# A change to a kernel

A Trainium2 kernel in raw Bass. Each change is traced through the code before it is run; then its result is given, and at the end why.

## The inputs

From the reference program:

~~~python
D_MODEL = 1024
BATCH = 1
SEQ = 512
DEPTH = 1
HEAD_DIM = 64
D_ATTN = D_MODEL // 2
D_RWKV = D_MODEL - D_ATTN
D_MIX = D_ATTN + D_RWKV
N_ATTN_HEADS = D_ATTN // HEAD_DIM
N_RWKV_HEADS = D_RWKV // HEAD_DIM
DILATED_BRANCHES = ((128, 1), (512, 4), (2048, 16))
Q_BLOCK = 128
LORA_DECAY = 32
LORA_AAA = 32
LORA_MV = 32
LORA_GATE = 96
D_FF = 4 * D_MODEL
NORM_EPS = 1e-6
GN_EPS = 64e-5
N_SHIFT = 3 * D_RWKV + LORA_DECAY + LORA_AAA + LORA_GATE
N_COLS_FIRST = 3 * D_ATTN + N_SHIFT
N_COLS_REST = N_COLS_FIRST + LORA_MV
N_ATTN_HEADS_2 = 8
ATTN_WIDTH = N_ATTN_HEADS_2 * HEAD_DIM
POOL_WIDTH = D_MODEL - ATTN_WIDTH
POOL_WINDOWS = (2, 4, 8, 16)
N_POOL_GROUPS = len(POOL_WINDOWS)
POOL_GROUP = POOL_WIDTH // N_POOL_GROUPS
IN_WIDTH = 3 * ATTN_WIDTH + POOL_WIDTH
MOBA_BLOCK = 256
MOBA_TOPK = 3
QUERY_CHUNK = 32
D_FF_2 = 4 * D_MODEL
EPS = 1e-6
_drawn_inputs = setup_inputs
def setup_inputs(seed=0):
    out = dict(first_inputs(seed))
    for name, value in second_inputs(seed + 1).items():
        if name != "x":
            out[name + "_2"] = value
    return out
def setup_inputs(seed=0):
    import zlib
    import numpy as np
    out = dict(_drawn_inputs(seed))
    spreads = {}
    factors = {'decay_up': 4.921,
     'aaa_a0': 3.62,
     'gn_w': 3.133,
     'gn_b': 8.0,
     'norm_mix_2': 7.107,
     'pool_scale_2': 21.851,
     'norm_mlp_2': 19.055,
     'norm_final_2': 7.401}
    for name, (base, spread) in spreads.items():
        noise = np.random.default_rng([zlib.crc32(name.encode()), seed]).standard_normal(out[name].shape)
        drawn = base * np.exp(spread * noise) if base else spread * noise
        out[name] = __import__('jax').numpy.asarray(drawn.astype(out[name].dtype))
    for name, factor in factors.items():
        out[name] = (out[name] * factor).astype(out[name].dtype)
    return out
~~~

## The kernel

This version passes the check below. Parts that the changes do not touch are left out, as marked.

~~~python
from contextlib import ExitStack
import numpy as np
import concourse.bass as bass
from concourse import mybir
F32 = mybir.dt.float32
F32R = mybir.dt.float32r
I32 = mybir.dt.int32
ALU = mybir.AluOpType
ACT = mybir.ActivationFunctionType
AX = mybir.AxisListType.X
P = 128
S = 512
TT = S // P
D = 1024
KT = D // P
H = 8
N = 64
HP = H // 2
F = 4 * D
HT = F // 2 // P
QT = D // P
KH = KT // 2
CH = 64
NB = S // P
GW = 256
# ... lines 26 to 43 left out
LEVELS = (2, 4, 8, 16, 32)
def program(nc, a, out):
    with ExitStack() as ctx:
        def sem(name):
            return ctx.enter_context(nc.semaphore(name))
        def held(stack):
            return lambda name, shape, dt=F32: stack.enter_context(nc.sbuf_tensor(name, shape, dt))
# ... lines 51 to 53 left out
        xn = sb("xn", [P, TT, D])
# ... lines 55 to 73 left out
        ones64 = sb("ones64", [P, P])
        centre = sb("centre", [P, P])
        rstd = sb("rstd", [P, S])
# ... lines 77 to 82 stand in the diff
        eps = sb("eps", [P, 3])
        qkscale = sb("qkscale", [P, 2])
        mhalf = sb("mhalf", [P, H])
        with ExitStack() as s:
            r = held(s)
            dt_hi = r("dt_hi", [P, 2, KH, GW], F32R)
        tmp = sb("tmp", [P, 4, S])
# ... lines 90 to 97 left out
        with ExitStack() as s:
            r = held(s)
            LA, KA, KG, Vb, Rm = [], [], [], [], []
# ... lines 101 to 108 left out
        with ExitStack() as s:
            r = held(s)
            a_hi = r("a_hi", [P, QT, S], F32R)
            a_lo = r("a_lo", [P, QT, S], F32R)
# ... lines 113 to 115 left out
            D2 = r("D2", [P, KH, GW])
# ... lines 117 to 131 left out
        with ExitStack() as s:
# ... lines 133 to 140 left out
            identc = r("identc", [P, CH])
# ... lines 142 to 200 left out
        D1 = hn_odd[:, :].rearrange("q (k n) -> q k n", n=GW)
# ... lines 202 to 208 left out
        Mt = tmp[:, 2:4, :].rearrange("q s (h n) -> q s h n", n=CH)
        Tm, Qm = (hsq[:, n, :].rearrange("q (h n) -> q h n", n=CH) for n in range(2))
        yc = rstd[:, :].rearrange("q (h n) -> q h n", n=N)
        first_LA = hn_odd[:, :].rearrange("q (e p a t) -> q e p a t", e=2, p=HP, a=2)
        LA = [first_LA, LA[1], LA[0], LA[1]]
        KA = [first_KA, KA[1], KA[0], KA[1]]
        Rm = [rstd[:, :].rearrange("q (h t) -> q h t", t=CH), Rm[1], Rm[0], Rm[1]]
        ps = ctx.enter_context(nc.psum_tensor("ps", [P, 8, S], F32))
# ... lines 217 to 219 left out
        names = (
            "consts_built", "eps_built", "row_loaded", "gain_spread", "page_loaded", "page_turned", "par_ready", "lora_loaded", "wpool_loaded",
            "gain_loaded", "part_squared", "pre_ready", "sd_ready", "x_rows_ready", "hn_ready", "rows_turned", "slot_free",
            "yg_ready", "hhi_ready", "third_hi", "third_lo",
            "hlo_ready", "w_hi_ready", "w_lo_ready", "mm_done", "tile_evacuated", "shifted", "squared", "square_f32",
            "lora_act", "lora_hi", "lora_lo", "lora_mm", "lora_evacuated", "kk_sq", "kk_ss", "kk_norm",
# ... lines 226 to 232 stand in the diff
            "pv_done", "o1_ready", "o_sd", "o_scaled", "o_turned", "mix_f32", "window_ready", "pooled",
            "wb_hi", "wb_lo", "half_hi", "half_lo", "d_hi", "s_sum", "u_ready", "c_added", "a_ready", "t_sum", "t_pool", "t_hi", "t_lo",
            "dt_sum", "dt_upper", "dt_lower", "d_sum", "db_hi", "db_lo",
            "last_added", "last_square", "last_inverse", "last_rows", "out_ready", "stored",
        )
        sm = {n: sem(n) for n in names}
        w_in = [sem("w_in_even"), sem("w_in_odd")]
# ... lines 240 to 253 left out
        T_LORA, T_RKV, T_QK1, T_V1, T_OUT1, T_FFN1 = 0, 2, 14, 22, 26, 34
        G_U2, G_IN2, G_OUT2, G_FFN2 = 49, 51, 57, 61
        T_U2, T_IN2, T_OUT2, T_FFN2 = 98, 102, 114, 122
# ... lines 257 to 264 left out
        A11, A12, SUM2, SUM1, SUM3, SUM4, A22 = range(7)
        def seven(q):
            return range(4 if q else 0)
        def seventh(b, q, u):
            return 12 * b + 4 * (q - 1) + u
# ... lines 270 to 276 stand in the diff
            return (2 * g + 5 * sum(group(b, q, u) < g for b in range(2) for q in range(4) for u in seven(q))
                    + 3 * sum(group(1, q, 7) < g for q in range(3)))
        def block_free(b, q, u, n):
            g = group(b, q, u)
            if u == 0 and b == 1:
                return done(g - 2) + {A11: SUM3, A12: SUM3, SUM2: SUM4, SUM1: SUM4, SUM3: A22, SUM4: A22, A22: SUM1}[n] + 1
            if u == 0:
                return done(g - 1 if n < SUM3 else g)
            return done(g - 1) + (0 if n == A22 else n + 1)
        def blocks(w, u, n, count=1):
            at_ = (n + (u % 2 if n == A22 else 0) + 4) % 8 * S
            return by_rows(w[:, at_:at_ + count * S])
        def block_at(b, q, u, n):
            order = (A11, SUM2, SUM1, A22, SUM4) if u == 0 else (A22, A11, SUM2, SUM1, SUM4)
# ... lines 291 to 296 stand in the diff
        def down_raw(q, part):
            j, k = divmod(part, 2)
            return w_raw[:, group(1, q, 6 + j) % 2, k::2, :]
        def down_at(q, n):
            return 5 * q + (A11, SUM2, SUM1, SUM3, SUM4).index(n) + 1
# ... lines 302 to 315 left out
        def cols_of(g):
            return slice(g * GW, (g + 1) * GW)
        def landed(g):
            twice = (G_IN2 + n for n, (kind, p) in enumerate(IN2) if kind == "qk")
            return 16 * (g // 2 + 1 + sum(t <= g and t % 2 == g % 2 for t in twice))
# ... lines 321 to 332 left out
        def _(sp):
            def load(g, src, i=None, per=0, n=GW):
                if not (i is None and g < 2):
                    sp.wait_ge(sm["w_lo_ready"], at(g - 1, i, per))
                sp.dma_start(w_raw[:, g % 2, :, 0:n], src.rearrange("(k p) n -> p k n", p=P))\
                    .then_inc(w_in[g % 2], 16)
            def load_x(c):
                sp.dma_start(xn[:, c, :], a["x"][0, rows(c), :]).then_inc(x_in[c], 16)
            def load_gain(dst, src):
                sp.dma_start(dst, src.broadcast_to([P, D])).then_inc(sm["gain_loaded"], 16)
# ... lines 343 to 372 left out
            def load_ffn(b, up, down, gains):
                for q in range(4):
                    g = group(b, q, 0)
                    for u in range(4):
                        if q and u > 1:
                            sp.wait_ge(sm["s_sum"], 4 * seventh(b, q, u - 2) + 4)
                        if u == 0 and q and paired(b, q - 1):
                            sp.wait_ge(sm["d_sum"], 4 * q)
# ... lines 381 to 436 left out
        def _(pe):
# ... lines 438 to 448 left out
                        pe.wait_ge(sm["tile_evacuated"], at(tile + j - 3, i, tper))
# ... lines 450 to 472 left out
                        pe.wait_ge(sm["tile_evacuated"], t - 3)
# ... lines 474 to 494 left out
                        pe.wait_ge(sm["tile_evacuated"], at(tile + b - 3, i, tper))
# ... lines 496 to 513 left out
                        pe.wait_ge(sm["tile_evacuated"], tile + c - 3)
# ... lines 515 to 543 left out
                                pe.wait_ge(sm["tile_evacuated"], t - 3)
# ... lines 545 to 551 left out
            def seven_products(b, q, u):
                g, tile, n = group(b, q, u), tile_at(b, q, u), seventh(b, q, u)
                low, high = slice(0, 2 * P), slice(2 * P, 4 * P)
# ... lines 555 to 557 left out
                def one(x, r, begin):
                    hi, lo = rhs[x]
                    o = region(b, q, u, r)
                    for k in range(KH):
                        whi, wlo = blocks(block_hi, u, x)[:, k, :], blocks(block_lo, u, x)[:, k, :]
                        mm(o, whi, hi[:, k, :], start=begin and k == 0, stop=False, skip_group_check=True)
                        mm(o, whi, lo[:, k, :], start=False, stop=False, skip_group_check=True)
                        m = mm(o, wlo, hi[:, k, :], start=False, stop=k == KH - 1, skip_group_check=True)
                    m.then_inc(sm["mm_done"], 1)
                pe.wait_ge(sm["tile_evacuated"], tile - 3)
# ... lines 568 to 570 left out
                    pe.wait_ge(sm["tile_evacuated"], tile - 2)
                one(A12, 1, True)
                pe.wait_ge(sm["wb_lo"], block_at(b, q, u, SUM2))
# ... lines 574 to 577 left out
                pe.wait_ge(sm["wb_lo"], block_at(b, q, u, SUM1))
                if u == 0:
                    pe.wait_ge(sm["tile_evacuated"], tile - 1)
# ... lines 581 to 584 left out
                pe.wait_ge(sm["wb_lo"], block_at(b, q, u, SUM4))
                if u == 0:
                    pe.wait_ge(sm["tile_evacuated"], tile)
                one(SUM4, 3, True)
                pe.wait_ge(sm["wb_lo"], block_at(b, q, u, A22))
                pe.wait_ge(sm["u_ready"], 3 * n + 3)
                one(A22, 0, False)
            def seven_down(q):
# ... lines 593 to 596 left out
                def one(x, r, begin):
                    o, whi, wlo = ps[:, 4 + r, :], down_block(block_hi, x), down_block(block_lo, x)
                    for half in range(2):
                        columns = slice(half * GW, (half + 1) * GW)
                        for k in range(KH):
                            if x == A11:
                                hi, lo = plain((k, 0), 0, half)
                            elif x == A12:
                                hi, lo = plain((k, 1), 0, half)
                            elif x == SUM4:
                                hi, lo = plain((k, 1), 1, half)
                            else:
                                t = {SUM1: 0, SUM2: 1, SUM3: 2, A22: 3}[x]
                                hi, lo = down_upper_t(t)[:, k, rows(half)], dt_lo[:, t, k, rows(half)]
                            mm(o[:, columns], hi, whi[:, k, :], start=begin and half + k == 0, stop=False, skip_group_check=True)
                            mm(o[:, columns], hi, wlo[:, k, :], start=False, stop=False, skip_group_check=True)
                            m = mm(o[:, columns], lo, whi[:, k, :], start=False, stop=k == KH - 1, skip_group_check=True)
                    m.then_inc(sm["mm_done"], 1)
# ... lines 615 to 618 left out
                pe.wait_ge(sm["db_lo"], down_at(q, SUM2))
                pe.wait_ge(sm["dt_lower"], 4 * q + 4)
                pe.wait_ge(sm["tile_evacuated"], tile + 1)
                one(SUM2, 0, False)
                pe.wait_ge(sm["db_lo"], down_at(q, SUM1))
                one(SUM1, 2, True)
                pe.wait_ge(sm["db_lo"], down_at(q, SUM3))
# ... lines 626 to 634 stand in the diff
                    if q == 0:
                        first_tiles(n, group(b, 0, 0), tile_at(b, 0, 0))
                        for u in (2, 3):
                            t = tile_at(b, 0, u)
                            product(group(b, 0, u), t, [(t + j) % 4 for j in range(2)], 0, h_hi, h_lo,
# ... lines 640 to 644 left out
                    for ks in (range(0, 6), range(6, 8)):
                        pe.wait_ge(sm["squared"], squares + ks[-1] + 1)
                        for c in range(TT):
                            if c % 2 == 0 and ks[0] == 0:
                                pe.wait_ge(sm["tile_evacuated"], tile + c // 2 - 3)
# ... lines 650 to 702 left out
            def norm_sum(p):
                pe.wait_ge(sm["kk_sq"], p + 1)
                mm(ps[:, 7, :], ones64[:, :], hsq[:, 0, :], start=True, stop=True).then_inc(sm["kk_ss"], 1)
            def bonus_sum(p):
                pe.wait_ge(sm["bonus_in"], p + 1)
                mm(ps[:, 6, :], ones64[:, :], tmp[:, 1, :], start=True, stop=True).then_inc(sm["bonus_sum"], 1)
# ... lines 709 to 724 left out
            same_first = ((0, 0), (1, 1), (1, 0), (0, 1))
# ... lines 726 to 751 left out
            def key_values(i):
# ... lines 753 to 757 left out
                for pair in (same_first[0:2], same_first[2:4]):
                    for p in range(HP):
                        for c, e in pair:
                            m = mm(ps[half[c], 2 + e, p * N:(p + 1) * N], KA[i][half[c], e, p, 0, :],
# ... lines 762 to 792 stand in the diff
                                m = mm(o, q, rm, start=True, stop=True)
                m.then_inc(sm["dt_done"], 1)
            def solve(i, b):
                pe.wait_ge(sm["r_final"], i + 1)
                pe.wait_ge(sm["gv_ready"], i + 1)
                for pair in (same_first[0:2], same_first[2:4]):
# ... lines 799 to 963 left out
            pe.wait_ge(sm["tile_evacuated"], T_OUT1)
# ... lines 965 to 1004 left out
                    pe.wait_ge(sm["tile_evacuated"], T_IN2 + 2 * IN2.index(("qk", p)) + 2)
# ... lines 1006 to 1018 left out
                    pe.wait_ge(sm["tile_evacuated"], T_IN2 + 2 * IN2.index(("v", p // 2)) + 2)
# ... lines 1020 to 1048 left out
                    pe.wait_ge(sm["tile_evacuated"], tile + j - 3)
# ... lines 1050 to 1064 left out
                        pe.wait_ge(sm["tile_evacuated"], tile + c // 2 - 3)
# ... lines 1066 to 1097 left out
                    pe.wait_ge(sm["tile_evacuated"], T_OUT2 + c - 3)
# ... lines 1099 to 1123 left out
        def _(act):
            af = nc.scalar.activation
            def split(g, i=None, per=0, n=GW):
                act.wait_ge(w_in[g % 2], at(landed(g), i, 8 * per))
                if not (i is None and g < 2):
                    act.wait_ge(sm["mm_done"], at(done(g - 1), i, 2 * per))
                af(w_hi[:, g % 2, :, 0:n], w_raw[:, g % 2, :, 0:n], ACT.Copy).then_inc(sm["w_hi_ready"], 1)
            def evacuate(g, j, tile, dst, i=None, per=0, func=ACT.Copy, scale=1.0, bank=None):
                act.wait_ge(sm["mm_done"], at(done(g) + j + 1, i, 2 * per))
                af(dst, ps[:, tile % 4 if bank is None else bank, :], func, scale=scale).then_inc(sm["tile_evacuated"], 1)
            def part(src, c, g):
                act.drain()
                af(hn[c % 2][:, 0:src.shape[-1]], src, ACT.Square, accum_out=ssq[:, c, g:g + 1]).then_inc(sm["part_squared"], 1)
# ... lines 1137 to 1147 left out
            def upper(n, c):
                for b in range(2):
                    act.wait_ge(sm["rows_turned"], 8 * n + 2 * c + b + 1)
                    af(h_hi[:, 4 * b:4 * b + 4, rows(c)], by_k(ps[:, 4 + 2 * (c % 2) + b, :]), ACT.Copy).then_inc(sm["hhi_ready"], 1)
# ... lines 1152 to 1156 left out
            def norm_pair(n, g, last, twice):
# ... lines 1158 to 1165 left out
                act.wait_ge(w_in[g % 2], landed(g))
# ... lines 1167 to 1175 left out
                act.wait_ge(w_in[(g + 1) % 2], landed(g + 1))
# ... lines 1177 to 1187 left out
            def upper_a(b, q, u):
                g = group(b, q, u)
                act.wait_ge(w_in[g % 2], landed(g))
                block_upper(b, q, u, A11, w_raw[:, g % 2, :, 0:P], 2).then_inc(sm["wb_hi"], 1)
            def upper_sum(b, q, u, n):
                act.wait_ge(sm["s_sum"], 4 * seventh(b, q, u) + {SUM1: 1, SUM2: 2, SUM3: 3, SUM4: 4}[n])
                src = {SUM1: S1, SUM2: S2, SUM3: raw(group(b, q, u), 2), SUM4: S4}[n]
                block_upper(b, q, u, n, src).then_inc(sm["w_hi_ready" if n == SUM3 else "wb_hi"], 1)
            def upper_a22(b, q, u):
                g = group(b, q, u)
                act.wait_ge(w_in[g % 2], landed(g))
                block_upper(b, q, u, A22, raw(g, 3)).then_inc(sm["wb_hi"], 1)
            def copied(b, q, u, step):
                at_, (product, j, n) = square_at(b, q, u), ((A11, 0, 0), (SUM2, 0, 1), (SUM3, 1, 1))[step]
                act.wait_ge(sm["mm_done"], done(group(b, q, u)) + product + 1)
                act.wait_ge(sm["squared"], at_ + j + 1)
                af(half_slot(b, q, u, j, n), region(b, q, u, 0), ACT.Copy).then_inc(sm["u_ready"], 1)
            def rest(b, q, u):
                act.wait_ge(sm["mm_done"], done(group(b, q, u)) + A22 + 1)
                af(half_slot(b, q, u, 1, 0), region(b, q, u, 0), ACT.Relu)
            def positive(b, q, u, j):
                if j == 0:
                    act.wait_ge(sm["c_added"], 4 * seventh(b, q, u) + 4)
                    o = tmp[:, 2 * (u % 2), :]
                else:
                    o = half_slot(b, q, u, 1, 1)
                af(o, o, ACT.Relu).then_inc(sm["tile_evacuated"], 1)
# ... lines 1215 to 1225 stand in the diff
                    act.wait_ge(w_in[g % 2], landed(g))
                    act.wait_ge(sm["mm_done"], done(g - 1))
                else:
                    act.wait_ge(sm["mm_done"], at_ + {SUM2: 0, SUM1: 0, SUM3: A11 + 1, SUM4: A12 + 1, A22: SUM2 + 1}[n])
                    if n != A22:
                        act.wait_ge(sm["d_sum"], 4 * q + {SUM1: 1, SUM2: 2, SUM3: 3, SUM4: 4}[n])
                src = {A11: down_raw(q, 0), A12: down_raw(q, 1), SUM1: D1[:, :, :], SUM2: D2[:, :, :], SUM3: down_raw(q, 2),
                       SUM4: D4[:, :, :], A22: down_raw(q, 3)}[n]
                af(down_block(block_hi, n), src, ACT.Copy).then_inc(sm["w_hi_ready" if n in (A12, A22) else "db_hi"], 1)
            def upper_down_t(q, n):
                act.wait_ge(sm["dt_sum"], 4 * q + 4)
                af(down_upper_t(n), dt_f32[:, n], ACT.Copy).then_inc(sm["dt_upper"], 1)
            def first_up(b, u, j):
                act.wait_ge(sm["squared"], square_at(b, 0, u) + j + 1)
                evacuate(group(b, 0, u), j, tile_at(b, 0, u) + j, tmp[:, 2 * (u % 2) + j, :], func=ACT.Relu)
            def upper_t(b, n):
# ... lines 1242 to 1246 left out
                af(th[:, (1, 0, 2, 3)[n]], src, ACT.Copy).then_inc(sm["t_hi"], 1)
            def down_upper(g, half):
                act.wait_ge(w_in[g % 2], landed(g))
# ... lines 1250 to 1290 left out
            def ffn(b):
                for u in range(4):
                    if u == 1:
                        g = group(b, 0, 2)
                        act.wait_ge(w_in[g % 2], landed(g))
# ... lines 1296 to 1339 left out
                                act.wait_ge(sm["tile_evacuated"], tile + 2 * c + j + 1)
# ... lines 1341 to 1345 left out
                                    .then_inc(sm["tile_evacuated"], 1)
# ... lines 1347 to 1372 left out
                af(zraw[:, j, 1:S + 1], ps[:, j, :], ACT.Copy).then_inc(sm["tile_evacuated"], 1)
# ... lines 1374 to 1426 left out
            nl = len(LEVELS)
            act.wait_ge(sm["prep_done"], HP + 1)
            act.wait_ge(sm["prep_pool"], HP + 1)
            def pair(b, w):
# ... lines 1431 to 1445 left out
            def key_values(i):
                act.wait_ge(sm["gv_done"], i + 1)
                af(KG[i % 2][:, :, N:2 * N].rearrange("q (e p) n -> q e p n", e=2),
                   pair(2, 256).rearrange("q e (p n) -> q e p n", n=N), ACT.Copy).then_inc(sm["gv_ready"], 1)
# ... lines 1450 to 1460 left out
            def output(i, b):
# ... lines 1462 to 1464 left out
                af(yc[:, :, :].rearrange("q (p e) n -> q e p n", e=2), pair(b, 256).rearrange("q e (p n) -> q e p n", n=N),
                   ACT.Copy).then_inc(sm["yc_ready"], 1)
# ... lines 1467 to 1469 left out
                af(ysq[:, :, :], yc[:, :, :], ACT.Square, scale=N ** -0.5).then_inc(sm["ysq_ready"], 1)
# ... lines 1471 to 1477 left out
            def turned_weights(m):
# ... lines 1479 to 1482 left out
                af(PT1[:, m % 2, 0:w], ps[:, 6, 0:w], ACT.Copy).then_inc(sm["pt_ready"], 1)
# ... lines 1484 to 1491 left out
            def upper_mix(c):
                af(h_hi[:, c, :], qkT[:, c, :], ACT.Copy).then_inc(sm["hhi_ready"], 1)
            def turned_mix(c):
                act.wait_ge(sm["o_turned"], c + 1)
                af(qkT[:, c, :], ps[:, 4 + c % 2, :], ACT.Copy, scale=cols("attn_out_gain", c)).then_inc(sm["mix_f32"], 1)
# ... lines 1497 to 1524 left out
            def natural_v(g, tile):
                for c in range(2):
                    split(g + c + 1)
                    for b in range(2):
# ... lines 1529 to 1532 left out
                        af(Vn[:, 2 * b:2 * b + 2, c * GW:(c + 1) * GW],
                           ps[:, (tile + 2 * c + b) % 4, :].rearrange("p (t n) -> p t n", t=2), ACT.Copy)\
                            .then_inc(sm["tile_evacuated"], 1)
            natural_v(G_V1, T_V1)
            turned_values(0)
# ... lines 1538 to 1547 stand in the diff
                        af(bonus[:, l, :], bonus[:, l, :], ACT.Identity, bias=cols("gn_b", l)).then_inc(sm["gates_folded"], 1)
                turned_keys(i)
            def upper_output(p, columns, blocks):
                act.wait_ge(sm["y_ready"], blocks)
                af(y_hi[:, p, columns], vy[:, p, columns], ACT.Copy).then_inc(sm["hhi_ready"], 1)
# ... lines 1553 to 1568 left out
            def turned_weights2(m):
# ... lines 1570 to 1572 left out
                af(PT2[:, m % 2, 0:w], ps[:, 6, 0:w], ACT.Copy).then_inc(sm["pt_ready"], 1)
            def tick(n):
# ... lines 1575 to 1580 left out
                if n in (12, 20):
                    p = (n - 12) // 8
                    act.wait_ge(sm["pv_done"], 4 * H + TT * (p + 1))
                    af(qkT[:, p, :], ps[:, 7, :], ACT.Copy).then_inc(sm["mix_f32"], 1)
                if n in (33, 34):
                    act.wait_ge(sm["mm_done"], done(G_OUT2))
                    af(h_hi[:, n - 33, :], qkT[:, n - 33, :], ACT.Copy).then_inc(sm["hhi_ready"], 1)
                if n in (36, 44):
                    p = 2 + (n - 36) // 8
                    act.wait_ge(sm["pv_done"], 4 * H + TT * (p + 1))
                    af(h_hi[:, p, :], ps[:, 7, :], ACT.Copy).then_inc(sm["hhi_ready"], 1)
# ... lines 1592 to 1599 left out
                        .then_inc(sm["tile_evacuated"], 1)
            def in_and_attention():
# ... lines 1602 to 1606 left out
                def upper_pooled(g):
                    act.wait_ge(sm["pooled"], g + 1)
                    af(m_hi[:, g, :], ps[:, 6 + g % 2, :], ACT.Copy, scale=cols("pool_scale_2", g)).then_inc(sm["hhi_ready"], 1)
# ... lines 1610 to 1643 left out
                act.wait_ge(sm["tile_evacuated"], tile + c + 1)
# ... lines 1645 to 1653 left out
            act.wait_ge(sm["tile_evacuated"], T_OUT2 + 4)
# ... lines 1655 to 1658 left out
                act.wait_ge(sm["tile_evacuated"], T_OUT2 + 4 + c + 1)
# ... lines 1660 to 1663 left out
                act.wait_ge(sm["tile_evacuated"], tile + c + 1)
# ... lines 1665 to 1671 left out
            act.wait_ge(sm["tile_evacuated"], tile + TT)
# ... lines 1673 to 1678 left out
        def _(dve):
# ... lines 1680 to 1700 left out
            def sums_ready(count, parts):
# ... lines 1702 to 1704 left out
                v.tensor_scalar(pre[:, :], pre[:, :], 1.0 / D, RMS_EPS, ALU.mult, ALU.add).then_inc(sm["pre_ready"], 1)
# ... lines 1706 to 1715 left out
            def norm_twice(n, g, sums, last):
                def residual(c, count):
                    inverse(c, sums + count)
                    v.scalar_tensor_tensor(out=xn[:, c, :], in0=yw[:, c, :], scalar=sd[:, c:c + 1], in1=xn[:, c, :],
                                           op0=ALU.mult, op1=ALU.add).then_inc(sm["x_rows_ready"], 1)
# ... lines 1721 to 1782 left out
            def added(b, q, u, step):
                n, j, half, r = ((A12, 0, 0, 1), (SUM1, 0, 1, 2), (SUM3, 1, 1, 2), (SUM4, 0, 1, 3))[step]
                dve.wait_ge(sm["mm_done"], done(group(b, q, u)) + n + 1)
# ... lines 1786 to 1789 left out
                o = half_slot(b, q, u, j, half)
                v.tensor_tensor(o, o, region(b, q, u, r), ALU.add).then_inc(sm["c_added"], 1)
            def square_low(b, q, u, j):
# ... lines 1793 to 1799 stand in the diff
                    return [(slice(c * P, (c + 1) * P), by_k(ps[:, 4 + 2 * c + k, :])) for c in range(2)]
                for tok, o in banks(1):
                    m = v.tensor_tensor(tf2[:, 0, :, tok], o, h_hi[:, 0:KH, 2 * P + tok.start:2 * P + tok.stop].bitcast(F32),
# ... lines 1803 to 1847 left out
            def lower_down(q, n):
                g = group(1, q, 6)
                if n in (A12, A22):
                    dve.wait_ge(sm["w_hi_ready"], g + (1 if n == A12 else 2))
                else:
                    dve.wait_ge(sm["db_hi"], down_at(q, n))
                src = {A11: down_raw(q, 0), A12: down_raw(q, 1), SUM1: D1[:, :, :], SUM2: D2[:, :, :], SUM3: down_raw(q, 2),
# ... lines 1855 to 1860 stand in the diff
            def add_product(q, x, r, half, j):
                dve.wait_ge(sm["mm_done"], done(group(1, q, 6)) + x + 1)
                o = xn[:, 2 * half:2 * half + 2, cols_of(2 + j)]
                v.tensor_tensor(o, o, two(ps[:, 4 + r, :]), ALU.add).then_inc(sm["tile_evacuated"], 1)
            def seven_down(q, before_last, before_end):
                lower_down(q, SUM2)
                lower_down(q, SUM1)
                add_product(q, A11, 0, 0, 0)
                lower_down(q, SUM3)
                dve.drain()
# ... lines 1871 to 1885 stand in the diff
                o = dst[:, 2 * j:2 * j + 2, columns]
                v.tensor_tensor(o, o, two(ps[:, (tile + j) % 4, :]), ALU.add).then_inc(sm["tile_evacuated"], 1)
            def ffn(b):
                sums_t()
                for u in range(4):
                    if u == 1:
                        g = group(b, 0, 2)
# ... lines 1893 to 1905 left out
                for q in range(4):
# ... lines 1907 to 1913 left out
                    if paired(b, q):
                        lower_down_t(q, 1)
                        lower_down_t(q, 0)
                        add_rows(xn, tile, g, 0, cols_of(0))
                        lower_down_t(q, 2)
                        lower_down_t(q, 3)
# ... lines 1920 to 1927 stand in the diff
                            lower_block(b, q + 1, 0, SUM2)
                            lower_block(b, q + 1, 0, SUM1)
                        seven_down(q, before_last, before_end)
                        continue
                    for c in range(4 if q < 3 else 2):
                        if c == 3:
                            for n in (A11, SUM2, SUM1):
# ... lines 1935 to 1985 left out
            def shift(slot, dst, mu):
                v.tensor_tensor(hn_odd[:, slot * S:(slot + 1) * S], zraw[:, slot, 0:S], zraw[:, slot, 1:S + 1], ALU.subtract)
                dve.drain()
                v.scalar_tensor_tensor(out=dst, in0=hn_odd[:, slot * S:(slot + 1) * S], scalar=mu, in1=zraw[:, slot, 1:S + 1],
                                       op0=ALU.mult, op1=ALU.add).then_inc(sm["shifted"], 1)
# ... lines 1991 to 2007 left out
            def prep_normed(p):
# ... lines 2009 to 2013 left out
                v.tensor_tensor(tmp[:, 2, :], tmp[:, 0, :], nrm, ALU.mult).then_inc(sm["kk_ready"], 1)
            def prep_last(p):
# ... lines 2016 to 2018 left out
                v.tensor_tensor(kap[:, p, :], tmp[:, 2, :], eE, ALU.mult).then_inc(sm["prep_done"], 1)
            def shift_tile(g, j):
                tile = T_RKV + 2 * (g - G_RKV) + j
                dve.wait_ge(sm["tile_evacuated"], tile + 1)
# ... lines 2023 to 2025 left out
                dve.wait_ge(sm["tile_evacuated"], j + 1)
# ... lines 2027 to 2055 left out
            nl = len(LEVELS)
# ... lines 2057 to 2083 left out
            def variance(i):
# ... lines 2085 to 2087 left out
                v.tensor_scalar(var[:, :], var[:, :], GN_EPS, None, ALU.add).then_inc(sm["var_ready"], 1)
# ... lines 2089 to 2159 left out
            biased(0)
            biased(1)
            for i in range(NB):
# ... lines 2163 to 2184 stand in the diff
                    .then_inc(sm["hlo_ready"], 1)
            normalised(NB - 2)
            for c in range(2, HP):
                lower(H_OUT1, c, qkT[:, c, :])
            scaled_output(NB - 2, 7)
            lower_output(1, slice(0, HP), slice(0, 2 * P))
# ... lines 2191 to 2201 left out
            v.tensor_tensor(vy[:, :, rows(3)], ysq[:, :, :].rearrange("q h n -> q (h n)").rearrange("q (p t) -> q p t", t=P),
                            bonus[:, :, rows(3)], ALU.add).then_inc(sm["y_ready"], 1)
# ... lines 2204 to 2240 left out
            def window(g):
                dve.wait_ge(sm["tile_evacuated"], T_U2 + g + 1)
                v.tensor_copy(upad[:, 0, 16:16 + S], uT[:, g, :])
                dve.drain()
                for s in range(g + 1):
                    src, dst = upad[:, s % 2, :], upad[:, (s + 1) % 2, :]
# ... lines 2247 to 2262 left out
                    .then_inc(sm["tile_evacuated"], 1)
# ... lines 2264 to 2271 left out
                    .then_inc(sm["tile_evacuated"], 1)
# ... lines 2273 to 2283 left out
                    .then_inc(sm["tile_evacuated"], 1)
# ... lines 2285 to 2311 left out
                v.tensor_tensor(o, o, ps[:, (T_OUT2 + c) % 4, :], ALU.add).then_inc(sm["tile_evacuated"], 1)
# ... lines 2313 to 2319 left out
                v.tensor_tensor(o, o, ps[:, (T_OUT2 + 4 + c) % 4, :], ALU.add).then_inc(sm["tile_evacuated"], 1)
# ... lines 2321 to 2331 left out
                last_sum(c, slice(2 * GW, 4 * GW)).then_inc(sm["tile_evacuated"], 1)
# ... lines 2333 to 2337 left out
            last_sum(2, slice(2 * GW, 4 * GW)).then_inc(sm["tile_evacuated"], 1)
# ... lines 2339 to 2344 left out
            last_sum(c, slice(3 * GW, 4 * GW), 4).then_inc(sm["tile_evacuated"], 1)
# ... lines 2346 to 2352 left out
        def _(pool):
# ... lines 2354 to 2412 left out
            for p in range(HP):
# ... lines 2414 to 2421 left out
                g_.tensor_tensor(bh[:, p, :], bh[:, p, :], tmp[:, 2, :], ALU.mult).then_inc(sm["prep_pool"], 1)
# ... lines 2423 to 2425 left out
            nl = len(LEVELS)
# ... lines 2427 to 2438 left out
            def first_inverse(i):
# ... lines 2440 to 2444 left out
                g_.tensor_tensor(Rm[i][:, :, :], spread(identc[:, :]), Rm[i][:, :, :], ALU.subtract).then_inc(sm["r0_ready"], 1)
            def level(i, l):
                n = nl * i + l
                if n > 1:
                    pool.wait_ge(sm["q_done"], n - 1)
                g_.tensor_tensor(Mt[:, n % 2, :, :], lower_part(i), spread(lmask[:, l + 1, :]), ALU.mult).then_inc(sm["m_ready"], 1)
# ... lines 2451 to 2453 left out
            def shifted_output(i):
                pool.wait_ge(sm["y_scaled"], i + 1)
                g_.tensor_tensor(vy[:, :, i * P:(i + 1) * P], ysq[:, :, :].rearrange("q h n -> q (h n)").rearrange("q (p t) -> q p t", t=P),
                                 bonus[:, :, i * P:(i + 1) * P], ALU.add).then_inc(sm["y_ready"], 1)
# ... lines 2458 to 2484 left out
            def sums_s(b, q, u):
                g, n = group(b, q, u), seventh(b, q, u)
                pool.wait_ge(w_in[g % 2], landed(g))
                if n:
                    pool.wait_ge(sm["wb_lo"], block_at(*before(b, q, u), SUM1))
                if u == 0 and paired(b, q - 1):
                    pool.wait_ge(sm["db_lo"], down_at(q - 1, SUM1))
                g_.tensor_tensor(S1, raw(g, 2), raw(g, 3), ALU.add).then_inc(sm["s_sum"], 1)
# ... lines 2493 to 2495 left out
            def last_sum(b, q, u):
                g, n = group(b, q, u), seventh(b, q, u)
                if n:
                    pool.wait_ge(sm["wb_lo"], block_at(*before(b, q, u), SUM4))
# ... lines 2500 to 2504 left out
                return (b, q - 1, 3) if q > 1 else (b - 1, 3, 3)
            def sums_dt(q, u):
# ... lines 2507 to 2528 stand in the diff
                g_.tensor_tensor(t3, t3, h_lo[:, 0:KH, 2 * P:4 * P].bitcast(F32), ALU.subtract).then_inc(sm["t_pool"], 1)
                pool.wait_ge(sm["t_sum"], 3 * b + 3)
                g_.tensor_tensor(t4, h_hi[:, KH:KT, 0:2 * P].bitcast(F32), tf1[:, 1], ALU.subtract)
                pool.drain()
                g_.tensor_tensor(t4, t4, h_lo[:, KH:KT, 0:2 * P].bitcast(F32), ALU.add).then_inc(sm["t_pool"], 1)
# ... lines 2534 to 2540 stand in the diff
                    sums_s(b, q, 1)
                    for u in range(4):
                        if u < 3:
# ... lines 2544 to 2554 stand in the diff
                columns = slice(P, 2 * P)
                g_.tensor_tensor(w_lo[:, g % 2, :, columns], w_raw[:, g % 2, :, columns],
                                 w_hi[:, g % 2, :, columns].bitcast(F32), ALU.subtract).then_inc(sm["w_lo_ready"], 1)
            pool.nop().then_inc(sm["squared"], 4)
            other_half(N_FFN1, G_FFN1)
            ffn(0, N_FFN1)
            for j in range(2):
                for u in range(2):
# ... lines 2563 to 2566 left out
                    g_.tensor_tensor(o, o, gpost[:, cols_of(j)].unsqueeze(1).broadcast_to([P, 2, GW]), ALU.mult).then_inc(sm["yg_ready"], 1)
            other_half(N_MIX2, G_U2)
            pool.wait_ge(sm["tile_evacuated"], T_U2 + 1)
# ... lines 2570 to 2599 left out
~~~

## The check

Each version is built for the chip and then run in the instruction-level simulator with its race detector on. The run must end, and the outputs must be finite and agree with the reference within bounds. A version can fail by a data race, a semaphore race, a deadlock, NaN or inf, wrong values, a read of memory that it has not written, or a refusal by the build. The simulator fills memory that was never written with NaN and refuses most reads of bytes that still belong to an earlier tile.

## Change 1, to the kernel above

~~~diff
--- before.py
+++ after.py
@@ -77,6 +77,9 @@
         with ExitStack() as s:
             r = held(s)
             D4 = r("D4", [P, KH, GW])
+        with ExitStack() as s:
+            r = held(s)
+            squares_odd = r("squares_odd", [P, 2, S])
         delta = sb("delta", [P, S])
         lncount = sb("lncount", [P, S])
         hsq = sb("hsq", [P, 2, S])
@@ -226,7 +229,7 @@
             "cum_ready", "lx_ready", "decays_ready", "kk_ready", "prep_pool",
             "bonus_in", "bonus_sum", "prep_done", "gates_folded", "scaled", "la_done", "la_masked", "ka_done", "ka_masked",
             "v_turned", "v_ready", "kap_turned", "kap_ready", "kt_turned", "kt_ready", "bt_turned", "bt_ready",
-            "gv_done", "gv_ready", "r0_ready", "t_ready", "m_ready", "q_done", "q0_ready", "q1_ready", "dt_done",
+            "gv_done", "gv_ready", "r0_ready", "t_ready", "m_ready", "q_done", "q_ready", "dt_done",
             "r_turned", "r_final", "wu_done", "wu_ready", "f_done", "f_ready", "yt_done", "yt_ready", "x_done", "s_ready",
             "y_local", "y_done", "yc_ready", "ysq_ready", "var_ready", "yrs_ready", "yn_ready", "yn_turned", "y_scaled", "y_ready",
             "bias_built", "p_scaled", "s_done", "max_ready", "p_ready", "p_turned", "pt_ready",
@@ -270,7 +273,7 @@
         def group(b, q, u):
             return (G_FFN1, G_FFN2)[b] + 8 * q + u
         def tile_at(b, q, u):
-            return (T_FFN1, T_FFN2)[b] + (16, 20)[b] * q + 2 * u
+            return (T_FFN1, T_FFN2)[b] + (16, 23)[b] * q + 2 * u
         def square_at(b, q, u):
             return 32 * b + 8 * q + 2 * u
         def done(g):
@@ -291,6 +294,8 @@
             return 5 * seventh(b, q, u) + order.index(n) + 1
         def paired(b, q):
             return b == 1 and q < 3
+        def square_slot(b, u, j):
+            return (squares_odd if b and u % 2 else hsq)[:, j, :]
         def down_block(w, n):
             at_ = {A11: 4, A12: 6, SUM2: 0, SUM1: 2, SUM3: 4, SUM4: 6, A22: 0}[n] * S
             return w[:, at_:at_ + 2 * S].rearrange("q (k n) -> q k n", n=GW)
@@ -626,9 +631,10 @@
                 pe.wait_ge(sm["tile_evacuated"], tile + 3)
                 one(SUM3, 0, False)
                 pe.wait_ge(sm["db_lo"], down_at(q, SUM4))
-                one(SUM4, 3, True)
+                pe.wait_ge(sm["tile_evacuated"], tile + 4)
+                one(SUM4, 2, False)
                 pe.wait_ge(sm["w_lo_ready"], g + 2)
-                pe.wait_ge(sm["tile_evacuated"], tile + 6)
+                pe.wait_ge(sm["tile_evacuated"], tile + 5)
                 one(A22, 0, False)
             def ffn(b, n, after_norm):
                 for q in range(4):
@@ -762,31 +768,34 @@
                                    Vb[i % 2][half[c], e * HP + p, :], start=True, stop=True)
                 m.then_inc(sm["gv_done"], 1)
             nl = len(LEVELS)
+            def other(l, c, e):
+                return c ^ e if l else c
+            def tiles(l):
+                return (((0, 0), (1, 0), (0, 1), (1, 1)),) if l else (same_first[0:2], same_first[2:4])
             def double(i, l):
                 n = nl * i + l
                 pe.wait_ge(sm["m_ready"], n + 1)
                 pe.wait_ge(sm["t_ready"], n + 1)
-                for pair in (same_first[0:2], same_first[2:4]):
+                for pair in tiles(l):
                     for p in range(HP):
                         for c, e in pair:
                             h = e * HP + p
-                            m = mm(ps[half[c], e, p * CH:(p + 1) * CH], Mt[half[c], n % 2, h, :], Tm[half[c], h, :],
+                            m = mm(ps[half[other(l, c, e)], e, p * CH:(p + 1) * CH], Mt[half[c], n % 2, h, :], Tm[half[c], h, :],
                                    start=True, stop=True)
                 m.then_inc(sm["q_done"], 1)
             def update(i, l):
                 n = nl * i + l
-                pe.wait_ge(sm["q0_ready"], n + 1)
-                pe.wait_ge(sm["q1_ready"], n + 1)
+                pe.wait_ge(sm["q_ready"], n + 1)
                 if l == 0:
                     pe.wait_ge(sm["r0_ready"], i + 1)
                 else:
                     pe.wait_ge(sm["r_turned"], (nl - 1) * i + l)
-                for pair in (same_first[0:2], same_first[2:4]):
+                for pair in tiles(l):
                     for p in range(HP):
                         for c, e in pair:
-                            h = e * HP + p
-                            q, rm = Qm[half[c], h, :], Rm[i][half[c], h, :]
-                            o = ps[half[c], e, p * CH:(p + 1) * CH]
+                            h, x = e * HP + p, half[other(l, c, e)]
+                            q, rm = Qm[x, h, :], Rm[i][x, h, :]
+                            o = ps[half[c], e, 256 + p * CH:256 + (p + 1) * CH]
                             if l < nl - 1:
                                 m = mm(o, rm, q, start=True, stop=True)
                             else:
@@ -1215,11 +1224,11 @@
             def square_high(b, q, u, j):
                 act.drain()
                 af(a_hi[:, 2 * u + j, :], tmp[:, 2 * (u % 2) + j, :], ACT.Square).then_inc(sm["a_ready"], 1)
-                act.wait_ge(sm["squared"], square_at(b, q, u) + j + 3)
-                summed = 4 * q + u if paired(b, q) else 12
-                if b == 1 and summed:
-                    act.wait_ge(sm["dt_sum"], summed)
-                af(hsq[:, j, :], tmp[:, 2 * (u % 2) + j, :], ACT.Square).then_inc(sm["square_f32"], 1)
+                if b == 1:
+                    act.wait_ge(sm["squared"], square_at(b, q, u) + j + 1)
+                    if 4 * q + u > 1:
+                        act.wait_ge(sm["dt_sum"], min(4 * q + u - 1, 12))
+                    af(square_slot(b, u, j), tmp[:, 2 * (u % 2) + j, :], ACT.Square).then_inc(sm["square_f32"], 1)
             def upper_down(q, n):
                 g, at_ = group(1, q, 6), done(group(1, q, 6))
                 if n in (A11, A12):
@@ -1538,10 +1547,11 @@
             for i in range(NB):
                 for l in range(nl):
                     n = nl * i + l
-                    act.wait_ge(sm["q_done"], n + 1)
-                    af(Qm[:, 0:HP, :], ps[:, 0, 0:256].rearrange("q (p t) -> q p t", t=CH), ACT.Copy).then_inc(sm["q0_ready"], 1)
                     beside(i, 2 * l)
                     attend(2 * n)
+                    act.wait_ge(sm["dt_done"], n + 1)
+                    dst, ready = (Tm, "t_ready") if l < nl - 1 else (Rm[i], "r_final")
+                    af(dst[:, :, :].rearrange("q (e p) t -> q e (p t)", e=2), ps[:, 0:2, 256:512], ACT.Copy).then_inc(sm[ready], 1)
                     beside(i, 2 * l + 1)
                     attend(2 * n + 1)
                     if i == 0 and l < HP:
@@ -1793,7 +1803,7 @@
                 at_ = square_at(b, q, u) + j
                 dve.wait_ge(sm["a_ready"], at_ + 1)
                 dve.wait_ge(sm["square_f32"], at_ + 1)
-                v.tensor_tensor(a_lo[:, 2 * u + j, :], hsq[:, j, :], a_hi[:, 2 * u + j, :].bitcast(F32), ALU.subtract)\
+                v.tensor_tensor(a_lo[:, 2 * u + j, :], square_slot(b, u, j), a_hi[:, 2 * u + j, :].bitcast(F32), ALU.subtract)\
                     .then_inc(sm["squared"], 1)
             def sums_t():
                 def banks(k):
@@ -1855,6 +1865,19 @@
                        SUM4: D4[:, :, :], A22: down_raw(q, 3)}[n]
                 v.tensor_tensor(down_block(block_lo, n), src, down_block(block_hi, n).bitcast(F32), ALU.subtract)\
                     .then_inc(sm["w_lo_ready" if n in (A12, A22) else "db_lo"], 1)
+            def sum_down(q, n):
+                g = group(1, q, 6)
+                if n == SUM1:
+                    dve.wait_ge(w_in[g % 2], landed(g))
+                    dve.wait_ge(w_in[(g + 1) % 2], landed(g + 1))
+                    dve.wait_ge(sm["dt_sum"], 4 * q + 4)
+                if n in (SUM2, SUM4):
+                    dve.drain()
+                dst, x, y, op = {SUM1: (D1[:, :, :], down_raw(q, 2), down_raw(q, 3), ALU.add),
+                                 SUM2: (D2[:, :, :], D1[:, :, :], down_raw(q, 0), ALU.subtract),
+                                 SUM3: (down_raw(q, 2), down_raw(q, 0), down_raw(q, 2), ALU.subtract),
+                                 SUM4: (D4[:, :, :], down_raw(q, 1), D2[:, :, :], ALU.subtract)}[n]
+                v.tensor_tensor(dst, x, y, op).then_inc(sm["d_sum"], 1)
             def lower_down_t(q, n):
                 dve.wait_ge(sm["dt_upper"], 4 * q + (1, 0, 2, 3).index(n) + 1)
                 v.tensor_tensor(dt_lo[:, n], dt_f32[:, n], down_upper_t(n).bitcast(F32), ALU.subtract).then_inc(sm["dt_lower"], 1)
@@ -1871,15 +1894,14 @@
                 add_product(q, A12, 1, 0, 0)
                 lower_down(q, SUM4)
                 add_product(q, SUM2, 0, 1, 0)
-                dve.drain()
-                add_product(q, SUM1, 2, 1, 0)
+                lower_down(q, A22)
                 add_product(q, SUM1, 2, 1, 1)
-                lower_down(q, A22)
+                before_last()
                 dve.drain()
                 add_product(q, SUM3, 0, 1, 1)
-                before_last()
-                add_product(q, SUM4, 3, 1, 0)
+                dve.drain()
                 before_end()
+                add_product(q, SUM4, 2, 1, 0)
                 add_product(q, A22, 0, 0, 1)
             def add_rows(dst, tile, g, j, columns):
                 dve.wait_ge(sm["mm_done"], done(g) + j + 1)
@@ -1920,8 +1942,11 @@
                         add_rows(xn, tile, g, 1, cols_of(0))
                         lower_down(q, A11)
                         lower_down(q, A12)
-                        for j in range(2):
-                            add_rows(xn, tile + 2, g + 1, j, cols_of(1))
+                        sum_down(q, SUM1)
+                        add_rows(xn, tile + 2, g + 1, 0, cols_of(1))
+                        for n in (SUM2, SUM3, SUM4):
+                            sum_down(q, n)
+                        add_rows(xn, tile + 2, g + 1, 1, cols_of(1))
                         def before_last():
                             lower_block(b, q + 1, 0, A11)
                         def before_end():
@@ -2163,22 +2188,20 @@
                 for l in range(nl):
                     n = nl * i + l
                     dve.wait_ge(sm["q_done"], n + 1)
-                    v.tensor_copy(Qm[:, HP:H, :], ps[:, 1, 0:256].rearrange("q (p t) -> q p t", t=CH)).then_inc(sm["q1_ready"], 1)
+                    v.tensor_tensor(Qm[:, :, :].rearrange("q (e p) t -> q e p t", e=2),
+                                    identc[:, :].unsqueeze(1).unsqueeze(1).broadcast_to([P, 2, HP, CH]),
+                                    ps[:, 0:2, 0:256].rearrange("q e (p t) -> q e p t", t=CH), ALU.subtract).then_inc(sm["q_ready"], 1)
                     beside(i, 2 * l)
                     attend(2 * n)
-                    dve.wait_ge(sm["dt_done"], n + 1)
-                    dt = ps[:, 0:2, 0:256]
-                    if l < nl - 1:
-                        t = Tm[:, :, :].rearrange("q (e p) t -> q e (p t)", e=2)
-                        v.tensor_tensor(t, t, dt, ALU.subtract).then_inc(sm["t_ready"], 1)
-                        dve.drain()
-                        v.transpose(Rm[i][:, :, :].rearrange("q h t -> q (h t)"), Tm[:, :, :].rearrange("q h t -> q (h t)"))\
-                            .then_inc(sm["r_turned"], 1)
-                    else:
-                        r = Rm[i][:, :, :].rearrange("q (e p) t -> q e (p t)", e=2)
-                        v.tensor_tensor(r, r, dt, ALU.subtract).then_inc(sm["r_final"], 1)
                     beside(i, 2 * l + 1)
                     attend(2 * n + 1)
+                    if l < nl - 1:
+                        dve.wait_ge(sm["t_ready"], n + 2)
+                        low, high, whole = slice(0, CH), slice(CH, P), slice(0, P)
+                        for dst, src, e in ((whole, whole, 0), (low, high, 1), (high, low, 1)):
+                            m = v.transpose(Rm[i][dst, e * HP:(e + 1) * HP, :].rearrange("q p t -> q (p t)"),
+                                            Tm[src, e * HP:(e + 1) * HP, :].rearrange("q p t -> q (p t)"))
+                        m.then_inc(sm["r_turned"], 1)
             def lower_output(n, p, columns):
                 dve.wait_ge(sm["hhi_ready"], H_OUT1 + HP + n)
                 v.tensor_tensor(y_lo[:, p, columns], vy[:, p, columns], y_hi[:, p, columns].bitcast(F32), ALU.subtract)\
@@ -2507,22 +2530,18 @@
                 pool.wait_ge(sm["square_f32"], square_at(1, q, u) + 2)
                 low, high = slice(0, 2 * P), slice(2 * P, 4 * P)
                 t1, t2, t3, t4 = (dt_f32[:, n, u, :] for n in range(4))
-                g_.tensor_tensor(t1, hsq[:, 0, high], hsq[:, 0, low], ALU.subtract)
-                g_.tensor_tensor(t3, hsq[:, 1, high], hsq[:, 0, high], ALU.subtract)
+                x, y = square_slot(1, u, 0), square_slot(1, u, 1)
+                g_.tensor_tensor(t1, x[:, high], x[:, low], ALU.subtract)
+                g_.tensor_tensor(t3, y[:, high], x[:, high], ALU.subtract)
                 pool.drain()
-                g_.tensor_tensor(t2, hsq[:, 1, high], t1, ALU.subtract)
+                g_.tensor_tensor(t2, y[:, high], t1, ALU.subtract)
                 pool.drain()
-                g_.tensor_tensor(t4, hsq[:, 1, low], t2, ALU.subtract).then_inc(sm["dt_sum"], 1)
-            def sums_down(q):
-                g = group(1, q, 6)
-                pool.wait_ge(w_in[g % 2], landed(g))
-                pool.wait_ge(w_in[(g + 1) % 2], landed(g + 1))
-                g_.tensor_tensor(D1[:, :, :], down_raw(q, 2), down_raw(q, 3), ALU.add).then_inc(sm["d_sum"], 1)
-                pool.drain()
-                g_.tensor_tensor(D2[:, :, :], D1[:, :, :], down_raw(q, 0), ALU.subtract).then_inc(sm["d_sum"], 1)
-                g_.tensor_tensor(down_raw(q, 2), down_raw(q, 0), down_raw(q, 2), ALU.subtract).then_inc(sm["d_sum"], 1)
-                pool.drain()
-                g_.tensor_tensor(D4[:, :, :], down_raw(q, 1), D2[:, :, :], ALU.subtract).then_inc(sm["d_sum"], 1)
+                g_.tensor_tensor(t4, y[:, low], t2, ALU.subtract).then_inc(sm["dt_sum"], 1)
+            def square_f32(b, q, u, j):
+                pool.wait_ge(sm["tile_evacuated"], tile_at(b, q, u) + j + 1)
+                pool.wait_ge(sm["squared"], square_at(b, q, u) + j + 3)
+                x = tmp[:, 2 * (u % 2) + j, :]
+                g_.tensor_tensor(hsq[:, j, :], x, x, ALU.mult).then_inc(sm["square_f32"], 1)
             def ffn(b, n):
                 pool.wait_ge(sm["t_sum"], 3 * b + 1)
                 t3, t4 = tf2[:, 0], tf2[:, 1]
@@ -2534,7 +2553,12 @@
                 if b == 1:
                     for u in range(4):
                         sums_dt(0, u)
-                    sums_down(0)
+                else:
+                    square_f32(b, 0, 0, 0)
+                    for u in range(4):
+                        if u:
+                            square_f32(b, 0, u, 0)
+                        square_f32(b, 0, u, 1)
                 for q in range(1, 4):
                     sums_s(b, q, 0)
                     last_sum(b, q, 0)
@@ -2544,11 +2568,16 @@
                             last_sum(b, q, u + 1)
                         if u and paired(b, q):
                             sums_dt(q, u - 1)
+                        if u and b == 0:
+                            square_f32(b, q, u - 1, 0)
+                            square_f32(b, q, u - 1, 1)
                         if u < 2:
                             sums_s(b, q, u + 2)
                     if paired(b, q):
                         sums_dt(q, 3)
-                        sums_down(q)
+                    if b == 0:
+                        square_f32(b, q, 3, 0)
+                        square_f32(b, q, 3, 1)
             def other_half(n, g):
                 pool.wait_ge(sm["w_hi_ready"], g + 1)
                 pool.wait_ge(sm["half_lo"], 2 * n - 1)
~~~

### Trace

1. The diff, in order:
 - New `squares_odd` [P,2,S], in its own stack after D4's.
 - `q0_ready`/`q1_ready` become `q_ready`.
 - `tile_at` stride for b=1 goes from 20 to 23.
 - `square_slot` chooses `hsq` or `squares_odd`.
 - PE `seven_down`: SUM4 goes to region 2 accumulating, with waits tile+4 and tile+5.
 - `double`/`update`: half crossing for l≥1, and update output at columns 256:512 of banks 0 and 1.
 - ACT `square_high`: the f32 square only for b=1, with new waits.
 - ACT copies Tm or Rm[i] out of PSUM.
 - `square_low` reads `square_slot`.
 - New DVE `sum_down`, called in `ffn`.
 - DVE `seven_down` is reordered and loses one add.
 - DVE forms I−Q in Qm, then three transposes.
 - Pool: `sums_dt` uses slots, `sums_down` goes, and `square_f32` is added for b=0.

2. `squares_odd` takes 2·512·4 = 4096 bytes, and D4 takes 4·256·4 = 4096. D4's stack closes first, so `squares_odd` lies on D4's bytes, later those of `delta` and `lncount`. Net growth is nil. Does D4's write hit live odd squares? `sum_down(q,SUM1)` waits `dt_sum` ≥ 4q+4, so Pool has finished reading them; `square_low` read them earlier on DVE, ahead of the drain before SUM4. Does `square_high(1,q+1,1,0)` overwrite D4 before `lower_down(q,SUM4)` reads it? `positive` with j=0 waits `c_added` ≥ 4·seventh(1,q+1,1)+4. DVE increments that in quarter q+1, after `seven_down(q)`. Closed.

3. Slot reuse for b=1: `squared` has a start of 4 from the nop. The wait t+1 therefore means square t−4 is lowered, which is the previous user among four slots. `dt_sum` ≥ min(4q+u−1,12): for q=0,u=2 it is 1 (index 0 done), for q=1,u=1 it is 4 (index 3), for q=3,u=1 it is 12 (index 11). These match the slot of u−2.

4. Solve, PE. For l=0 `other` gives c; for l≥1 it gives c^e. `double` has operands on half c and writes half c^e of bank e. `update` reads Qm and Rm on half x=c^e and writes half c. Could two row tiles meet in one bank and quadrant? In bank 1 the upper half is written only from row half 0, and the lower only from row half 1; bank 0 pairs 0 with 0 and 1 with 1. No meeting, by the Trainium skill's PSUM page, which counts collisions per bank and quadrant.

5. Does Rm lie on the crossed half when l=1 reads it? DVE transposes e=0 whole and e=1 low to high and high to low, so it does. At the last level the output is on half c and ACT copies it to Rm[i] uncrossed. Counts: DVE waits `t_ready` ≥ n+2; with one seed per block and four ACT copies, after level l of block i the count is 5i+1+l+1 = n+2. `r_turned` is 4 per block, matching `(nl - 1) * i + l`. `q_ready` is n+1 after each level. DVE reads columns 0:256 after `q_done`, and PE writes 256:512 only after `q_ready`, so the bank is not shared in time. ACT reads after `dt_done`, and within a block the next `double` waits `t_ready`. These close.

6. The 32×32 blockwise transpose (the Trainium skill's VectorE page) is enough for the transposes done up to level 3, where Tm has blocks of at most 32.

7. `sum_down`: SUM1 waits both w_in parities and the drains precede SUM2 and SUM4, which read D1 and D2. SUM3 reads parts 0 and 2 and overwrites part 2 after SUM1 read it, behind the drain that precedes SUM2. ACT waits `d_sum` 4q+1 to 4q+4, in the order SUM1, SUM2, SUM3, SUM4 that DVE issues. Operands are SBUF fp32, legal on DVE.

8. Pool `square_f32` for b=0: waits `tile_evacuated` for the tile and `squared` t+3, so square t−2, the last user of hsq slot j, is lowered. Its order against the hidden DVE lines of `ffn` cannot be checked here.

9. Now the tile count. The increments of `tile_evacuated` in one paired quarter of b=1, before the change: the up part has 4 units × 2 = 8 (`first_up` for q=0, `positive` for q≥1). `add_rows` gives 2 for g and 2 for g+1 = 4. `seven_down` had A11, A12, SUM2, SUM1, SUM1, SUM3, SUM4, A22 = 8. The total is 20, the old constant.

10. After the change `seven_down` has A11, A12, SUM2, SUM1 (2,1,1), SUM3, SUM4 (2,1,0), A22 = 7. PE waits agree with this: tile+3 after SUM2, tile+4 after SUM1, tile+5 after SUM3. The total is 8+4+7 = 19. The constant is now 23.

11. Does any added line supply the missing 4? The new ACT copies increment `t_ready` or `r_final`; `sum_down` increments `d_sum`; Pool's `square_f32` increments `square_f32`. None touches `tile_evacuated`, and hidden lines are unchanged.

12. Run q=1, b=1. T_FFN2 = 122. After q=0 the semaphore can stand at 122+19 = 141. `tile_at(1,1,0)` = 122+23 = 145. `seven_products(1,1,0)` begins with `pe.wait_ge(sm["tile_evacuated"], tile - 3)`, which is 142. Can a later increment come first? The q=1 increments come from `positive`, which for j=0 waits `c_added`; `added` waits `mm_done` of q=1's products, which PE has not issued. ACT is in order, so j=1 of that unit waits behind it. 141 < 142 for ever.

13. Was the old stride perhaps slack? No: for u=0 PE waits `tile_evacuated` ≥ tile before SUM4, so exactly all earlier evacuations. With 19 available, any stride above 19 blocks by then.

14. Weighing: the solve, slot reuse and D4 overlap close. The stride leaves PE blocked at the first seven-product unit of quarter 1 in the second feed-forward, on every schedule. The printed lines show no earlier fault. The forecast is a hang.

Verdict before the run: it deadlocks (chance of passing: 3 in 100).

### Result

The version deadlocked.

~~~text
DeadlockException: Deadlock detected!
simulate(): machine quiescent with 6 timeline(s) still parked — deadlock:
  Core 0: ACT waits for PE, PE waits for ACT.
  The program has branches, so an instruction said to be still to come may never run.
  Core 0: ACT is stuck at I-12667 (EventSemaphore, just before kernel.py:1213): mm_done (Sem124) is 201 and must be >= 202. PE I-8678 (Matmult, kernel.py:570) would add 1, but comes 12 instructions after I-8666, where PE is stuck; 113 more instructions would add to it.
  Core 0: PE is stuck at I-8666 (EventSemaphore, just before kernel.py:568): tile_evacuated (Sem125) is 141 and must be >= 142. ACT I-12714 (Activation, kernel.py:1223) would add 1, but comes 31 instructions after I-12667, where ACT is stuck; 53 more instructions would add to it.
  Core 0: SP is stuck at I-267 (EventSemaphore, just before kernel.py:342): s_sum (Sem207) is 55 and must be >= 56. PL I-16086 (TensorTensor, kernel.py:2524) would add 1, but comes 1 instruction after I-16085, where PL is stuck; 40 more instructions would add to it.
  Core 0: PL is stuck at I-16085 (Drain, just before kernel.py:2524): wb_lo (Sem203) is 64 and must be >= 65. DVE I-15038 (TensorTensor, kernel.py:1773) would add 1, but DVE is stuck at it; 55 more instructions would add to it.
  Core 0: DVE is stuck at I-15038 (TensorTensor, kernel.py:1773): wb_hi (Sem202) is 64 and must be >= 65. ACT I-12671 (Activation, kernel.py:1196) would add 1, but comes 3 instructions after I-12667, where ACT is stuck; 55 more instructions would add to it.
~~~

## Trying a fix

Steps 10 and 12 found it: PE holds at `tile_evacuated` 141, needing 142 (`tile - 3`), while ACT holds at `mm_done` 201, needing 202. Stride 23 in `tile_at` counts evacuations nobody makes; a repair must supply 19, the real total, since every wait offset already fits seven.

~~~diff
--- before.py
+++ after.py
@@ -274,5 +274,5 @@
             return (G_FFN1, G_FFN2)[b] + 8 * q + u
         def tile_at(b, q, u):
-            return (T_FFN1, T_FFN2)[b] + (16, 23)[b] * q + 2 * u
+            return (T_FFN1, T_FFN2)[b] + (16, 19)[b] * q + 2 * u
         def square_at(b, q, u):
             return 32 * b + 8 * q + 2 * u
~~~

With 19, quarter 1 starts at tile 141, exactly what DVE and ACT have delivered, so `tile - 3` up to `tile` can all be met; quarters 2 and 3 repeat the count. The bank index `tile % 4` now shifts by three each quarter, where stride 20 kept it fixed; left-out lines likely take it from `tile_at`. The remaining risk is a fault in quarters 1 to 3 that the hang hid, such as a missed order on the new square slots. Chance of passing: 90 in 100.

The patched version passed the check.

The run confirms the fault: with 19 the second feed-forward goes past quarter 1, and the hidden fault that the forecast allowed for did not show in the simulator; the patched version was not run on a chip. It cures the fault, since the constant now equals the increments. It adds no wait and takes back no other line of the change. The printed code shows no other place with this stride.

## Why change 1 failed

The rule comes from the code: `tile_at` must count exactly the `tile_evacuated` increments made before a tile. Before the change 20 matched 8 + 4 + 8, with one for each `add_product` call. A chip would hang too (not run): the value can never arrive, and the Trainium skill's page on debugging hangs lists unsatisfiable semaphore waits as a cause.

The trace in hindsight. Steps 9 to 12 decided it, and they hold. Step 12 argued through `positive` and `c_added`; the message shows ACT parked earlier, in `copied`, on `mm_done`, which is the same cycle. Step 4's "only" for bank 1 holds from `l` = 1 on: at `l` = 0 `other` returns `c`, so both halves are written uncrossed. Step 3's "previous user" fails for the first two squares of b=1: the last squares in `hsq` were 30 and 31 of b=0, which are t−2 and not t−4, so the wait t+1 does not cover them; their order rests on the code between the two feed-forwards, partly left out. Step 9's totals lean on left-out loops of ACT and DVE; the stop at 141 and the pass with 19 support them. Step 8 left the order of `square_f32` against hidden DVE lines open; the patched version keeps that code and passed, which settles it for the simulator only.

To carry over. When a change removes or adds a call that increments a counting semaphore, or edits a constant from which waits on it are computed, recount the increments per loop trip and compare the total with every stride or base constant from which waits on that semaphore are computed.
